# A change to a kernel

A Trainium2 kernel in raw Bass. Each change is traced through the code before it is run; then its result is given, and at the end why.

## The inputs

From the reference program:

~~~python
D_MODEL = 1024
BATCH = 1
SEQ = 256
DEPTH = 2
ATTN_HEADS = 8
HEAD_DIM = 64
ATTN_WIDTH = ATTN_HEADS * HEAD_DIM
LRU_BLOCKS = 8
LRU_BLOCK_W = 64
LRU_WIDTH = LRU_BLOCKS * LRU_BLOCK_W
MIX_WIDTH = ATTN_WIDTH + LRU_WIDTH
IN_COLS = 3 * ATTN_WIDTH + 2 * LRU_WIDTH
DILATED_PAIRS = ((128, 1), (512, 4), (2048, 16))
Q_BLOCK = 128
ROT_DIM = HEAD_DIM // 4
ROPE_THETA = 500000.0
ATTN_SCALE = 1.0 / math.sqrt(HEAD_DIM)
NEG_INF = -1e30
CONV_W = 4
LRU_C = 8.0
D_FF = 3584
N_EXPERTS = 8
TOP_K = 2
N_DENSE = (DEPTH + 1) // 2
N_MOE = DEPTH // 2
RMS_EPS = 1e-6
kernel_name = "hymba_dilated_rglru_moe_trunk"
_drawn_inputs = setup_inputs
def setup_inputs(seed: int = 0) -> dict:
    key = jax.random.key(seed)
    ks = jax.random.split(key, 26)
    f32 = jnp.float32
    def nrm(k, shape, fan_in):
        return jax.random.normal(k, shape, f32) * (fan_in ** -0.5)
    def gain(k, shape):
        return 1.0 + 0.02 * jax.random.normal(k, shape, f32)
    x = jax.random.normal(ks[0], (BATCH, SEQ, D_MODEL), f32)
    offset = jax.random.randint(ks[1], (BATCH, 1), 0, 4096, dtype=jnp.int32)
    positions = (offset + jnp.arange(SEQ, dtype=jnp.int32)[None, :]).astype(jnp.int32)
    u = jax.random.uniform(ks[2], (DEPTH, LRU_WIDTH), f32, 0.9, 0.999)
    a0 = u ** (1.0 / LRU_C)
    lru_lambda = jnp.log(a0) - jnp.log1p(-a0)
    return {
        "x": x,
        "positions": positions,
        "pre_mix_g": gain(ks[3], (DEPTH, D_MODEL)),
        "w_in": nrm(ks[4], (DEPTH, D_MODEL, IN_COLS), D_MODEL),
        "conv_w": nrm(ks[5], (DEPTH, CONV_W, LRU_WIDTH), CONV_W),
        "conv_b": 0.02 * jax.random.normal(ks[6], (DEPTH, LRU_WIDTH), f32),
        "w_rgate": nrm(ks[7], (DEPTH, LRU_BLOCKS, LRU_BLOCK_W, LRU_BLOCK_W), LRU_BLOCK_W),
        "b_rgate": 0.02 * jax.random.normal(ks[8], (DEPTH, LRU_WIDTH), f32),
        "w_igate": nrm(ks[9], (DEPTH, LRU_BLOCKS, LRU_BLOCK_W, LRU_BLOCK_W), LRU_BLOCK_W),
        "b_igate": 0.02 * jax.random.normal(ks[10], (DEPTH, LRU_WIDTH), f32),
        "lru_lambda": lru_lambda,
        "attn_out_g": gain(ks[11], (DEPTH, ATTN_WIDTH)),
        "lru_out_g": gain(ks[12], (DEPTH, LRU_WIDTH)),
        "w_out": nrm(ks[13], (DEPTH, MIX_WIDTH, D_MODEL), MIX_WIDTH),
        "post_mix_g": gain(ks[14], (DEPTH, D_MODEL)),
        "pre_ffn_g": gain(ks[15], (DEPTH, D_MODEL)),
        "post_ffn_g": gain(ks[16], (DEPTH, D_MODEL)),
        "dense_w_gate": nrm(ks[17], (N_DENSE, D_MODEL, D_FF), D_MODEL),
        "dense_w_up": nrm(ks[18], (N_DENSE, D_MODEL, D_FF), D_MODEL),
        "dense_w_down": nrm(ks[19], (N_DENSE, D_FF, D_MODEL), D_FF),
        "router_w": nrm(ks[20], (N_MOE, D_MODEL, N_EXPERTS), D_MODEL),
        "moe_w_gate": nrm(ks[21], (N_MOE, N_EXPERTS, D_MODEL, D_FF), D_MODEL),
        "moe_w_up": nrm(ks[22], (N_MOE, N_EXPERTS, D_MODEL, D_FF), D_MODEL),
        "moe_w_down": nrm(ks[23], (N_MOE, N_EXPERTS, D_FF, D_MODEL), D_FF),
    }
def setup_inputs(seed=0):
    import zlib
    import numpy as np
    out = dict(_drawn_inputs(seed))
    spreads = {}
    factors = {'b_rgate': 8.0, 'b_igate': 8.0}
    for name, (base, spread) in spreads.items():
        noise = np.random.default_rng([zlib.crc32(name.encode()), seed]).standard_normal(out[name].shape)
        drawn = base * np.exp(spread * noise) if base else spread * noise
        out[name] = __import__('jax').numpy.asarray(drawn.astype(out[name].dtype))
    for name, factor in factors.items():
        out[name] = (out[name] * factor).astype(out[name].dtype)
    return out
~~~

## The kernel

This version passes the check below. Parts that the changes do not touch are left out, as marked.

~~~python
from contextlib import ExitStack
import math
import numpy as np
import concourse.bass as bass
from concourse import mybir
F32 = mybir.dt.float32
F32R = mybir.dt.float32r
I32 = mybir.dt.int32
ALU = mybir.AluOpType
ACT = mybir.ActivationFunctionType
AX_X = mybir.AxisListType.X
P = 128
T = 256
TT = T // P
D = 1024
DK = D // P
# ... lines 17 to 29 left out
UCOLS = 2048
HCOLS = UCOLS // 2
RING = 7
AHEAD = 7
FC = UCOLS // DK
NCH = FF // FC
FPC = FC // P
# ... lines 37 to 47 left out
def dense_units():
    order = [("gate", 0), ("up", 0)]
    for c in range(1, NCH):
        order += [("gate", c), ("up", c), ("down", c - 1)]
    return order + [("down", NCH - 1)]
def expert_units():
    def two(kind, c):
        return [(kind, c, 0), (kind, c, 1)]
    order = two("gate", 0) + two("up", 0)
    for c in range(1, ENC):
        order += two("gate", c) + two("up", c) + two("down", c - 1)
    return order + two("down", ENC - 1)
# ... lines 60 to 62 left out
PRE = []
# ... lines 64 to 69 left out
assert NEU % RING == 0 and (2 * NEU) % AHEAD == 0
PRE_AT = {u: n for n, u in enumerate(PRE)}
# ... lines 72 to 75 left out
CONST_COLS = [("ident", P), ("tri", P), ("iota", P), ("mask", T), ("inv_freq", HALF),
              ("first", EXPERTS), ("chunk0", NCAND), ("cand_e", NCAND), ("nth", NEXTRA),
              ("row0", EXPERTS), ("row_gap", EXPERTS), ("last", EXPERTS)]
def columns(table):
    at, out = 0, {}
    for name, n in table:
        out[name] = (at, at + n)
        at += n
    return out, at
PAR, NPAR = columns(PARAM_COLS)
CON, NCON = columns(CONST_COLS)
def constants():
# ... lines 88 to 92 left out
    put("ident", p == np.arange(P)[None, :])
# ... lines 94 to 108 left out
PRE_MIX, ATTN, POST_MIX, PRE_FFN, POST_FFN = range(5)
STATS = [(0, PRE_MIX, _t) for _t in range(TT)]
for _l in range(LAYERS):
    STATS += [(_l, ATTN, _t) for _t in range(TT)]
    STATS += [(_l, w, _t) for _t in range(TT) for w in (POST_MIX, PRE_FFN)]
    STATS += [s for _t in range(TT) for s in ((_l, POST_FFN, _t), (_l + 1, PRE_MIX, _t)) if s[0] < LAYERS]
STAT_AT = {s: n for n, s in enumerate(STATS)}
def stat(layer, which, tt):
    return STAT_AT[layer, which, tt]
def build(nc, x, positions, consts, params, gains, attn_gains, gate_blocks, in_units, out_units,
          dense_gate, dense_up, dense_down, moe_gate, moe_up, moe_down, out):
    with ExitStack() as ctx:
        def sb(name, shape, dt=F32):
            return ctx.enter_context(nc.sbuf_tensor(name, shape, dt))
        def sem(name):
            return ctx.enter_context(nc.semaphore(name))
        ring = sb("ring", [P, RING, UCOLS])
        w_hi = sb("w_hi", [P, AHEAD, HCOLS], F32R)
        w_lo = sb("w_lo", [P, AHEAD, HCOLS], F32R)
# ... lines 128 to 139 left out
        act_hi = sb("act_hi", [P, 4, T], F32R)
        act_lo = sb("act_lo", [P, 4, T], F32R)
# ... lines 142 to 194 left out
        silu = flat(lru_a).rearrange("p (a c) -> p a c", a=2)
        prod = flat(lru_b).rearrange("p (a c) -> p a c", a=2)
# ... lines 197 to 200 left out
        gate_sum = flat(lru_d)[:, 0:FPC * T].rearrange("p (f t) -> p f t", f=FPC)
# ... lines 202 to 204 left out
        q_hi, k_hi = act_hi, act_lo
        q_lo, k_lo = (q_lo0[:, :, :], hT_lo[:, 0:2, :]), (k_lo0[:, :, :], hT_hi[:, 0:2, :])
        psum = ctx.enter_context(nc.psum_tensor("psum", [P, 8, 512], F32))
        ps = [psum[:, i, :] for i in range(8)]
        COMB_BANKS = (2, 3, 6, 7)
        SCORE_BANKS = (0, 4)
# ... lines 211 to 216 left out
        ident = cc("ident")
# ... lines 218 to 226 left out
        lo_ready = sem("lo_ready")
        half_done = sem("half_done")
# ... lines 229 to 265 left out
        probs_ready = sem("probs_ready")
        probs_tr = sem("probs_tr")
        probsT_ready = sem("probsT_ready")
        pv_done = sem("pv_done")
        o_ready = sem("o_ready")
        on_ready = sem("on_ready")
        o_tr = sem("o_tr")
        mixA_hi = sem("mixA_hi")
        mixA_ready = sem("mixA_ready")
        tile0_done = sem("tile0_done")
        x_updated = sem("x_updated")
        gate_copied = sem("gate_copied")
        up_copied = sem("up_copied")
        gate_summed = sem("gate_summed")
# ... lines 280 to 285 stand in the diff
        logitsT_copied = sem("logitsT_copied")
        logits_ready = sem("logits_ready")
        top_diff = sem("top_diff")
        exp_diff = sem("exp_diff")
        mask_ready = sem("mask_ready")
        slots_mm = sem("slots_mm")
        routed = sem("routed")
        pick_ready = sem("pick_ready")
        gathered = sem("gathered")
        rows_zero = sem("rows_zero")
        y_stored = sem("y_stored")
        dest_ready = sem("dest_ready")
        scattered = sem("scattered")
        rows_loaded = sem("rows_loaded")
# ... lines 300 to 322 left out
        def _(sync):
# ... lines 324 to 328 left out
            source = {"gate": dense_gate, "up": dense_up, "down": dense_down}
            for n, (kind, layer, i) in enumerate(PRE):
                if n >= RING:
                    sync.wait_ge(lo_ready, 2 * (n - RING + 1))
# ... lines 333 to 339 left out
            source_e = {"gate": moe_gate, "up": moe_up, "down": moe_down}
            def item_loads(item, expert, final=False):
                for n, (kind, c, i) in enumerate(EXPERT_UNITS):
                    sync.wait_ge(lo_ready, item * (2 * NEU) + 2 * (NPRE + n - RING + 1))
                    sync.dma_start(ring[:, (NPRE + n) % RING, :],
                                   source_e[kind][expert, 2 * c + i]).then_inc(unit_loaded[(NPRE + n) % RING], 16)
                    if (kind, c, i) == ("gate", 4, 0) and not final:
# ... lines 347 to 364 left out
        def _(pool):
            pool.wait_ge(std_ready, stat(0, PRE_FFN, TT - 1) + 1)
            pool.memset(flat(lru_g), 0.0).then_inc(rows_zero, 1)
            pool.wait_ge(std_ready, stat(1, PRE_FFN, TT - 1) + 1)
# ... lines 369 to 383 left out
        def _(pe):
            def product(dst, stationary, moving, start, stop):
                s_hi, s_lo = stationary
                m_hi, m_lo = moving
                pe.matmul(dst, s_hi, m_hi, start=start, stop=False)
                pe.matmul(dst, s_hi, m_lo, start=False, stop=False)
                return pe.matmul(dst, s_lo, m_hi, start=False, stop=stop)
            def warm(n, bank):
                for _ in range(n):
                    pe.matmul(ps[bank], ones[:, :], ones[:, :].unsqueeze(1).to_broadcast([P, 4, P]),
                              start=True, stop=True)
            def half_at(h):
                return w_hi[:, h % AHEAD, :], w_lo[:, h % AHEAD, :]
            def cols(w, lo, n, width):
                return lambda k: tuple(v[:, k * width + lo:k * width + lo + n] for v in w)
            def hT(k, a=0, b=T):
                return hT_hi[:, k, a:b], hT_lo[:, k, a:b]
            def turn_rows_of(n, tt):
                for half in range(2):
                    pe.wait_ge(hn_ready, 2 * (TT * n + tt) + half + 1)
                    for k in range(4):
                        kk = 4 * half + k
# ... lines 406 to 413 stand in the diff
                    pe.wait_ge(consts_loaded, 16)
# ... lines 415 to 420 stand in the diff
                warm(1 + (n == 0), 7)
            def norm_wait(layer, which, half, tt=TT - 1):
                pe.wait_ge(hT_ready, 4 * (2 * layer + (which == PRE_FFN)) + 2 * tt + half + 1)
            def channels(n, bank, layer=None):
                for s in range(2):
                    if layer is not None:
                        norm_wait(layer, PRE_MIX, s)
                    pe.wait_ge(lo_ready, 2 * n + s + 1)
                    for j in range(2):
                        w = cols(half_at(2 * n + s), j * P, P, FC)
                        for k in range(4):
                            mm = product(ps[bank + j][:, 0:T], w(k), hT(4 * s + k),
                                         start=(s == 0 and k == 0), stop=(s == 1 and k == 3))
                    mm.then_inc(half_done, 1)
            def tokens(n, bank, i, halves=(0, 1)):
                for s in halves:
                    pe.wait_ge(lo_ready, 2 * n + s + 1)
                    w = cols(half_at(2 * n + s), 0, EC, EC)
                    for tt in range(TT):
                        for k in range(2):
                            kk = 4 * i + 2 * s + k
                            mm = product(ps[bank + tt], hT(kk, tt * P, (tt + 1) * P), w(k),
                                         start=(kk == 0), stop=(kk == DK - 1))
                    mm.then_inc(half_done, 1)
            def mixer(layer):
                first = PRE_AT[("in", layer, 0)]
                norm_transposes(layer, PRE_MIX)
# ... lines 448 to 466 left out
                def turn_heads(half, bank):
                    pe.wait_ge(rot_ready, TT * (2 * layer + half + 1))
                    pe.wait_ge(qk_evac, 2 * layer + half + 1)
                    for t in range(4):
                        for tt in range(TT):
                            mm = pe.transpose(ps[bank + t // 2][:, (t % 2) * T + tt * P:(t % 2) * T + tt * P + P],
                                              qk[:, tt, half * AW + t * P:half * AW + (t + 1) * P], ident)
                    mm.then_inc(qk_tr, 1)
                def values(n, at, s, tt):
                    if tt == 0:
                        pe.wait_ge(lo_ready, 2 * n + s + 1)
                    w = cols(half_at(2 * n + s), 0, FC, FC)
                    for k in range(4):
                        mm = product(ps[2 + tt][:, at * FC:(at + 1) * FC], hT(4 * s + k, tt * P, (tt + 1) * P), w(k),
                                     start=(s == 0 and k == 0), stop=(s == 1 and k == 3))
                    if tt == TT - 1:
                        mm.then_inc(half_done, 1)
# ... lines 484 to 514 left out
                def turn(h):
# ... lines 516 to 518 left out
                    for b in range(3):
                        mm = pe.transpose(ps[1][:, b * P:(b + 1) * P], probs[:, h % 2, b * P:(b + 1) * P], ident)
# ... lines 521 to 533 left out
                def project(n, s, k, tiles=range(TT)):
                    if 0 in tiles:
                        pe.wait_ge(lo_ready, 2 * n + s + 1)
                    for tt in tiles:
                        for half in range(2):
                            w = cols(half_at(2 * n + s), half * 512, 512, D)(0)
                            mm = product(ps[2 + 2 * tt + half], hT(k, tt * P, (tt + 1) * P), w,
                                         start=(k == LJ), stop=(k == LJ - 1))
                    if TT - 1 in tiles:
                        mm.then_inc(half_done, 1)
# ... lines 544 to 569 left out
                def turn_out(tt):
                    pe.wait_ge(on_ready, TT * layer + tt + 1)
                    for k in range(LJ):
                        mm = pe.transpose(ps[tt][:, k * P:(k + 1) * P], o_at[:, tt, k * P:(k + 1) * P], ident)
# ... lines 574 to 583 left out
            def last_two(n):
                def piece(back, s, tt):
                    c, h = NCH - 1 - back, 2 * (n - back) + s
                    if tt == 0:
                        pe.wait_ge(act_ready, c + 1)
                        pe.wait_ge(lo_ready, h + 1)
                    f = FPC * (c % 2) + s
                    a = (act_hi[:, f, tt * P:(tt + 1) * P], act_lo[:, f, tt * P:(tt + 1) * P])
                    for half in range(2):
                        w = cols(half_at(h), half * 512, 512, D)(0)
                        mm = product(ps[2 + 2 * tt + half], a, w, start=False, stop=(back == 0 and s == 1))
                    return mm
                piece(1, 0, 0)
                piece(1, 1, 0)
                piece(1, 0, 1).then_inc(half_done, 1)
                piece(0, 0, 0)
                piece(0, 1, 0).then_inc(tile0_done, 1)
# ... lines 601 to 614 stand in the diff
                    if (kind, c) == ("down", NCH - 2):
                        continue
                    if (kind, c) == ("down", NCH - 1):
# ... lines 618 to 625 stand in the diff
                            for tt in range(TT):
                                a = (act_hi[:, f, tt * P:(tt + 1) * P], act_lo[:, f, tt * P:(tt + 1) * P])
                                for half in range(2):
                                    w = cols(half_at(2 * n + s), half * 512, 512, D)(0)
                                    mm = product(ps[2 + 2 * tt + half], a, w, start=(c == 0 and s == 0),
                                                 stop=False)
                        else:
                            for f in range(FPC):
                                w = cols(half_at(2 * n + s), f * P, P, FC)
                                for k in range(4):
                                    pe.matmul(ps[bank + f], w(k)[0], hT_both[:, 4 * s + k, :, :].rearrange("p a t -> p (a t)"),
                                              start=(s == 0 and k == 0), stop=False)
                                for k in range(4):
                                    mm = pe.matmul(ps[bank + f][:, 0:T], w(k)[1], hT_hi[:, 4 * s + k, :],
                                                   start=False, stop=(s == 1 and k == 3))
                        mm.then_inc(half_done, 1)
# ... lines 642 to 644 left out
            norm_transposes(1, PRE_FFN)
            for k in range(DK):
                if k % 4 == 0:
                    norm_wait(1, PRE_FFN, k // 4)
                mm = product(ps[4][0:EXPERTS, 0:T], (rw_hi[:, k, :], rw_lo[:, k, :]), hT(k),
# ... lines 650 to 652 left out
            for tt in range(TT):
                mm = pe.transpose(ps[5][:, tt * EXPERTS:(tt + 1) * EXPERTS],
                                  logitsT[0:EXPERTS, tt * P:(tt + 1) * P], ident[0:EXPERTS, 0:EXPERTS])
# ... lines 656 to 662 left out
            def gather(b, bank):
                for k in range(4):
                    for tt in range(TT):
                        mm = pe.matmul(ps[bank][:, k * C:(k + 1) * C],
# ... lines 667 to 669 left out
            def turn_rows(b, bank):
                for k in range(4):
                    mm = pe.transpose(ps[bank][:, k * C:(k + 1) * C], rows_in[:, (4 * b + k) * P:(4 * b + k + 1) * P],
                                      ident)
# ... lines 674 to 681 left out
            def expert_item(item, final):
                def turn_prod(c):
                    pe.wait_ge(prod_ready, item * ENC + (NCH + c + 1))
                    for f in range(ETC):
                        mm = pe.transpose(ps[6][:, f * C:(f + 1) * C], prod[:, c % 2, f * P:(f + 1) * P], ident)
                    mm.then_inc(prod_tr, 1)
                for n, (kind, c, i) in enumerate(EXPERT_UNITS):
                    if (kind, c) == ("gate", 0):
                        pe.wait_ge(tok_ready, item * 2 + (i + 1))
                    if (kind, c, i) == ("up", c, 0) and c >= 1:
                        turn_prod(c - 1)
                    if final and (kind, c, i) == ("down", 0, 1):
                        pe.wait_ge(pick_g_ready, 1)
                        for tt in range(TT):
                            mm = pe.transpose(ps[7][:, tt * P:(tt + 1) * P], pick_g[:, tt, :], ident)
                        mm.then_inc(pick_tr, 1)
                    if (kind, c, i) == ("down", ENC - 2, 1):
# ... lines 699 to 703 left out
                    if kind == "down" and i == 0:
                        pe.wait_ge(act_ready, item * ENC + (NCH + c + 1))
                    if final and (kind, c, i) == ("down", ENC - 1, 1):
                        h = 2 * (NPRE + n)
                        pe.wait_ge(lo_ready, item * (2 * NEU) + (h + 2))
                        for half in range(2):
                            for s in range(2):
                                f, at = 2 + s, slice((c % 2) * P, (c % 2 + 1) * P)
                                mm = product(ps[4 + half], (act_hi[:, f, at], act_lo[:, f, at]),
                                             cols(half_at(h + s), half * 512, 512, D)(0), start=False, stop=(s == 1))
                            if half == 0:
                                mm.then_inc(down0_done, 1)
                        mm.then_inc(half_done, 2)
                        continue
                    for s in range(2):
                        h = 2 * (NPRE + n) + s
                        pe.wait_ge(lo_ready, item * (2 * NEU) + (h + 1))
                        if kind == "down":
                            f = 2 * i + s
                            a = (act_hi[:, f, (c % 2) * P:(c % 2 + 1) * P], act_lo[:, f, (c % 2) * P:(c % 2 + 1) * P])
                            for half in range(2):
                                w = cols(half_at(h), half * 512, 512, D)(0)
                                mm = product(ps[4 + half], a, w, start=(c == 0 and f == 0),
                                             stop=(c == ENC - 1 and f == ETC - 1))
                        else:
                            w = cols(half_at(h), 0, EC, EC)
                            for k in range(2):
                                kk = 4 * i + 2 * s + k
                                mm = product(ps[2 * (c % 2) + (kind == "up")], hT(kk, 0, C), w(k),
                                             start=(kk == 0), stop=(kk == DK - 1))
                        mm.then_inc(half_done, 1)
# ... lines 735 to 739 left out
            for o, bank in enumerate(COMB_BANKS):
# ... lines 741 to 743 left out
                pe.matmul(ps[bank], pick_gT[:, tt * P:(tt + 1) * P],
                          ye[:, half * 512:(half + 1) * 512], start=True, stop=True).then_inc(comb_ready, 1)
        @block.scalar
        def _(act):
# ... lines 748 to 767 left out
            def split_hi(h, item=None):
                n = h // 2
                loaded, done = 16 * (n // RING + 1), h - AHEAD + 1
# ... lines 771 to 774 left out
                if h >= AHEAD:
                    act.wait_ge(half_done, done)
                act.activation(w_hi[:, h % AHEAD, :], ring[:, n % RING, (h % 2) * HCOLS:(h % 2 + 1) * HCOLS],
                               ACT.Copy).then_inc(hi_ready, 1)
            def keep_up(units, halves=AHEAD):
                while split_next[0] < 2 * units + halves:
                    split_hi(split_next[0])
                    split_next[0] += 1
# ... lines 783 to 792 left out
            def sumsq_x(n, tt):
# ... lines 794 to 796 left out
                    act.wait_ge(x_updated, TT * (n - 1) + tt + 1)
                sumsq(stat(n // 2, PRE_FFN if n % 2 else PRE_MIX, tt), xs[:, tt, :])
            def tokens_of(tt):
                return psum[:, 2 + 2 * tt:4 + 2 * tt, :].rearrange("p a b -> p (a b)")
            def norm_hi(n, tt):
                for half in range(2):
                    act.wait_ge(norm_tr, 4 * n + 2 * tt + half + 1)
                    act.activation(hT_hi[:, 4 * half:4 * half + 4, tt * P:(tt + 1) * P],
                                   ps[2 * tt + half].rearrange("p (k c) -> p k c", k=4),
                                   ACT.Copy).then_inc(hT_hi_ready, 1)
            def norm_site(n, layer, which, tile1_halves):
                floors = [epsR[:, layer, tt:tt + 1] if which == POST_MIX else None for tt in range(TT)]
                load_sqrt()
                act.wait_ge(tile0_done, n)
                if which == POST_MIX:
                    act.wait_ge(epsR_ready, layer + 1)
                sumsq(stat(layer, which, 0), tokens_of(0), floor=floors[0])
                sumsq_x(n, 0)
                act.wait_ge(half_done, tile1_halves)
                sumsq(stat(layer, which, 1), tokens_of(1), floor=floors[1])
                norm_hi(n, 0)
                sumsq_x(n, 1)
                norm_hi(n, 1)
            def small_functions():
                act.wait_ge(params_loaded, 16)
                a, b = PAR["router_w"]
                act.activation(rw_hi[:, :, :], par[:, a:b].rearrange("p (k e) -> p k e", k=DK),
                               ACT.Copy).then_inc(rw_hi_ready, 1)
                act.wait_ge(angles_ready, 1)
                act.activation(cs[:, :, :, :], small[:, 2:4, :, :], ACT.Sin).then_inc(cs_ready, 1)
                act.wait_ge(explam_ready, 1)
                act.activation(sp[:, 1, :], sp[:, 0, :], ACT.Exp, scale=-1.0).then_inc(explam_ready, 1)
            act.wait_ge(cleared, 1)
            def mixer(layer):
                first = PRE_AT[("in", layer, 0)]
# ... lines 832 to 841 left out
                for i in range(2):
                    act.wait_ge(half_done, 2 * (first + i + 1))
                    act.activation(u_pad[:, 2 * i:2 * i + 2, TAPS - 1:], psum[:, 2 * i:2 * i + 2, 0:T],
                                   ACT.Copy).then_inc(u_evac, 1)
# ... lines 846 to 848 left out
                for i in range(2):
                    act.wait_ge(half_done, 2 * (first + i + 3))
                    act.activation(lru_g[:, 2 * i:2 * i + 2, :], psum[:, 4 + 2 * i:6 + 2 * i, 0:T],
# ... lines 852 to 854 left out
                for j in range(LJ):
                    act.wait_ge(gates_mm, LJ * layer + j + 1)
                    bank = ps[j]
                    act.activation(lru_a[:, j, :], bank[:, 0:T], ACT.Sigmoid, bias=pc("b_rgate", layer * LJ + j))
                    act.activation(lru_b[:, j, :], bank[:, T:2 * T], ACT.Sigmoid,
# ... lines 860 to 876 left out
                def heads_hi(half, bank):
                    act.wait_ge(qk_tr, 2 * layer + half + 1)
                    for hi, b in ((q_hi, bank), (k_hi, bank + 1)):
                        act.activation(hi[:, 2 * half:2 * half + 2, :], ps[b].rearrange("p (a t) -> p a t", a=2),
                                       ACT.Copy).then_inc(qkT_hi_ready, 1)
                def values_out(half):
                    act.wait_ge(half_done, 2 * (first + 9 + half))
                    d = slice(half * FC, (half + 1) * FC)
                    act.activation(v_at[:, :, d], psum[:, 2:4, d], ACT.Copy).then_inc(v_evac, 1)
# ... lines 886 to 888 left out
                for h in range(HEADS):
# ... lines 890 to 896 left out
                    if h == 1:
                        keep_up(first + 8, AHEAD + 1)
# ... lines 899 to 905 left out
                    if h == 4:
                        keep_up(first + 9, AHEAD + 1)
# ... lines 908 to 915 left out
                for tt in range(TT):
                    act.wait_ge(o_tr, 2 * layer + tt + 1)
                    act.activation(hT_hi[:, 0:LJ, tt * P:(tt + 1) * P], ps[tt].rearrange("p (k c) -> p k c", k=LJ),
                                   ACT.Copy).then_inc(mixA_hi, 1)
                act.wait_ge(on_ready, TT * (layer + 1))
                load_pre_gain(2 * layer + 1)
                keep_up(first + 12)
                norm_site(2 * layer + 1, layer, POST_MIX, 2 * (first + 14))
                load_post_gain(2 * layer + 1)
                if layer + 1 < LAYERS:
                    load_pre_gain(2 * layer + 2)
                keep_up(first + 13)
                keep_up(first + 14)
            mixer(0)
            n0 = PRE_AT[("gate", 0, 0)]
            for n, (kind, c) in enumerate(DENSE_UNITS):
                if (kind, c) == ("gate", 2):
                    act.wait_ge(rows_zero, 1)
                    act.dma_start(x_rows.rearrange("(m c) d -> c m d", c=C),
# ... lines 935 to 946 stand in the diff
                if n + 2 < len(DENSE_UNITS):
# ... lines 948 to 958 stand in the diff
                                   ACT.Copy).then_inc(act_hi_ready, 1)
            norm_site(2, 0, POST_FFN, 2 * (n0 + len(DENSE_UNITS)))
            mixer(1)
            act.wait_ge(top_diff, 1)
            act.activation(top[:, 3, :], top[:, 2, :], ACT.Exp).then_inc(exp_diff, 1)
            def tok_hi(first):
                for b, bank in enumerate((7, 3)):
                    act.wait_ge(gathered, first + (b + 1))
                    act.activation(hT_hi[:, 4 * b:4 * b + 4, 0:C], ps[bank].rearrange("p (k c) -> p k c", k=4),
                                   ACT.Copy).then_inc(tok_hi_ready, 1)
            tok_hi(0)
            act.wait_ge(routed, 1)
            extras = act.value_load(extra_i[0:1, 0:1], min_val=0, max_val=NEXTRA)
            def expert_item(item, final):
                def turned_hi(c):
                    act.wait_ge(prod_tr, item * ENC + (c + 1))
                    act.activation(act_hi[:, :, (c % 2) * P:(c % 2 + 1) * P], ps[6].rearrange("p (f c) -> p f c", f=ETC),
                                   ACT.Copy).then_inc(act_hi_ready, 1)
                for n, (kind, c, i) in enumerate(EXPERT_UNITS):
                    if kind == "up" and i == 1:
                        act.wait_ge(half_done, item * (2 * NEU) + 2 * (NPRE + n + 1))
                        act.activation(silu[:, c % 2, :], ps[2 * (c % 2)], ACT.Silu).then_inc(silu_ready, 1)
                    if kind == "gate" and i == 1 and c >= 1:
                        turned_hi(c - 1)
                    if (kind, c, i) == ("down", ENC - 2, 0):
                        turned_hi(ENC - 1)
                    if final and (kind, c, i) == ("gate", 1, 0):
                        act.wait_ge(y_stored, item * 16 + 32)
                        act.activation(ssq[:, 0:1], eps[:, :], ACT.Copy).then_inc(y_all, 1)
                    if final and (kind, c, i) == ("down", 0, 1):
                        act.wait_ge(pick_tr, 1)
                        act.activation(pick_gT, ps[7][:, 0:T], ACT.Copy).then_inc(pick_gT_ready, 1)
                    if not final and (kind, c, i) == ("down", ENC - 1, 0):
                        tok_hi(item * 2 + 2)
                    if (kind, c, i) == ("down", ENC - 1, 1):
                        if final:
                            act.wait_ge(down0_done, 1)
                            act.activation(ye[:, 0:512], ps[4], ACT.Copy).then_inc(ye0_ready, 1)
                        else:
                            act.wait_ge(half_done, item * (2 * NEU) + 2 * (NPRE + NEU))
                            act.wait_ge(y_stored, item * 16 + 32)
                            act.activation(ye, psum[:, 4:6, :].rearrange("p a b -> p (a b)"),
                                           ACT.Copy).then_inc(ye_ready, 1)
                            act.wait_ge(ye_ready, item + 1)
                            act.dma_start(y_items[item], ye).then_inc(y_stored, 16)
                    for s in range(2):
                        h = 2 * (NPRE + n) + s + AHEAD
# ... lines 1006 to 1015 left out
        def _(dve):
# ... lines 1017 to 1022 left out
            def split_lo(h, item=None):
                ready = h + 1 if item is None else item * (2 * NEU) + (h + 1)
                dve.wait_ge(hi_ready, ready)
                dve.tensor_tensor(w_lo[:, h % AHEAD, :],
                                  ring[:, (h // 2) % RING, (h % 2) * HCOLS:(h % 2 + 1) * HCOLS],
                                  w_hi[:, h % AHEAD, :].bitcast(F32), ALU.subtract).then_inc(lo_ready, 1)
            def keep_up(units, halves=AHEAD):
                while split_next[0] < 2 * units + halves:
                    split_lo(split_next[0])
                    split_next[0] += 1
            def minus(dst, value, hi):
                return dve.tensor_tensor(dst, value, hi.bitcast(F32), ALU.subtract)
# ... lines 1035 to 1061 left out
            def router_lo():
                dve.wait_ge(rw_hi_ready, 1)
                a, b = PAR["router_w"]
                minus(rw_lo[:, :, :], par[:, a:b].rearrange("p (k e) -> p k e", k=DK), rw_hi[:, :, :])
# ... lines 1066 to 1091 left out
            def normalise(n, tt):
                r = stat(n // 2, PRE_FFN if n % 2 else PRE_MIX, tt)
# ... lines 1094 to 1101 left out
            def norm_lo(n, tt):
                for half in range(2):
                    dve.wait_ge(hT_hi_ready, 4 * n + 2 * tt + half + 1)
                    minus(hT_lo[:, 4 * half:4 * half + 4, tt * P:(tt + 1) * P],
                          ps[2 * tt + half].rearrange("p (k c) -> p k c", k=4),
                          hT_hi[:, 4 * half:4 * half + 4, tt * P:(tt + 1) * P]).then_inc(hT_ready, 1)
            def weighted(layer, which, tt):
                if tt == 0:
                    dve.wait_ge(gain_loaded, 16 * (2 * layer + (which == POST_FFN) + 1))
                dve.wait_ge(sumsq_ready, stat(layer, which, tt) + 1)
                link(dve.tensor_tensor(hn[:, tt, :], from_banks(tt), gain[:, 1, :], ALU.mult))
            def update(layer, which, tt):
                r = stat(layer, which, tt)
                factor(r)
                dve.scalar_tensor_tensor(out=xs[:, tt, :], in0=hn[:, tt, :], scalar=rstd[:, r:r + 1],
                                         in1=xs[:, tt, :], op0=ALU.mult, op1=ALU.add).then_inc(x_updated, 1)
            def norm_site(n, layer, which):
                weighted(layer, which, 0)
                update(layer, which, 0)
                normalise(n, 0)
                weighted(layer, which, 1)
                update(layer, which, 1)
                norm_lo(n, 0)
                normalise(n, 1)
                norm_lo(n, 1)
            def from_banks(tt):
                return psum[:, 2 + 2 * tt:4 + 2 * tt, :].rearrange("p a b -> p (a b)")
            def rotate(layer, half, tt):
                heads = qk[:, tt, half * AW:(half + 1) * AW].rearrange("p (h d) -> p h d", d=DH)
                rot = rot_at[:, tt, :, :, :]
                t1, t2 = heads[:, :, 0:HALF], heads[:, :, HALF:ROT]
                sin = cs[:, 0, tt, :].unsqueeze(1).to_broadcast([P, HEADS, HALF])
                cos = cs[:, 1, tt, :].unsqueeze(1).to_broadcast([P, HEADS, HALF])
                if half + tt > 0:
                    dve.wait_ge(rot_ready, TT * (2 * layer + half) + tt)
                dve.tensor_tensor(rot[:, 0, :, :], t1, cos, ALU.mult)
# ... lines 1138 to 1142 left out
            def mixer(layer):
                first = PRE_AT[("in", layer, 0)]
# ... lines 1145 to 1178 left out
                def heads_in(half):
                    dve.wait_ge(half_done, 2 * (first + 6 + 2 * half))
                    dve.tensor_copy(qk[:, :, half * AW:(half + 1) * AW],
                                    psum[:, 4 + 2 * half:6 + 2 * half, :]).then_inc(qk_evac, 1)
                    dve.wait_ge(qk_evac, 2 * layer + half + 1)
                def heads_lo(half, bank):
                    for i, (hi, lo, b) in enumerate(((q_hi, q_lo, bank), (k_hi, k_lo, bank + 1))):
                        t = slice(2 * half, 2 * half + 2)
                        dve.wait_ge(qkT_hi_ready, 4 * layer + 2 * half + i + 1)
                        minus(lo[half], ps[b].rearrange("p (a t) -> p a t", a=2), hi[:, t, :]).then_inc(qkT_ready, 1)
# ... lines 1189 to 1216 left out
                def mask_head(h):
# ... lines 1218 to 1220 left out
                    bank = ps[SCORE_BANKS[h % 2]]
                    for tt, c, of_mask in ((0, slice(0, P), cc("mask", P, T)), (1, slice(P, 3 * P), cc("mask"))):
                        ins = dve.tensor_tensor_reduce(masked[:, h % 2, c], bank[:, c], of_mask, -SCALE, -3 * SCALE * NEG,
# ... lines 1224 to 1230 left out
                for h in range(HEADS + 1):
# ... lines 1232 to 1234 left out
                    if h == 1:
                        dve.wait_ge(half_done, 2 * (first + 9) + 1)
# ... lines 1237 to 1247 left out
                    if h == 3:
                        keep_up(first + 8, AHEAD + 1)
                    if h == 4:
                        keep_up(first + 9)
                    if h == 5:
                        keep_up(first + 9, AHEAD + 1)
# ... lines 1254 to 1266 left out
                    if tt == 0:
                        dve.wait_ge(attn_g_loaded, 16 * (layer + 1))
                    dve.scalar_tensor_tensor(out=o_at[:, tt, :], in0=o_at[:, tt, :], scalar=rstd[:, r:r + 1],
                                             in1=attn_g, op0=ALU.mult, op1=ALU.mult).then_inc(on_ready, 1)
                for tt in range(TT):
                    dve.wait_ge(mixA_hi, 2 * layer + tt + 1)
                    minus(hT_lo[:, 0:LJ, tt * P:(tt + 1) * P], ps[tt].rearrange("p (k c) -> p k c", k=LJ),
                          hT_hi[:, 0:LJ, tt * P:(tt + 1) * P]).then_inc(mixA_ready, 1)
                keep_up(first + 11)
                keep_up(first + 12)
                norm_site(2 * layer + 1, layer, POST_MIX)
                if layer + 1 < LAYERS:
                    keep_up(first + 13)
                    keep_up(first + 14)
# ... lines 1281 to 1292 stand in the diff
                if n + 2 < len(DENSE_UNITS):
# ... lines 1294 to 1300 stand in the diff
            norm_site(2, 0, POST_FFN)
            mixer(1)
            dve.wait_ge(logitsT_ready, 1)
            dve.tensor_copy(logitsT[0:EXPERTS, :], ps[4][0:EXPERTS, 0:T]).then_inc(logitsT_copied, 1)
            dve.wait_ge(logits_ready, 1)
            logits = ps[5][:, 0:TT * EXPERTS].rearrange("p (t e) -> p t e", t=TT)
            def col(i):
                return top[:, i, :].unsqueeze(2).to_broadcast([P, TT, EXPERTS])
            def one_hot(logits, best, dst):
                link(dve.tensor_reduce(top[:, best, :], logits, AX_X, ALU.max))
                for tt in range(TT):
                    ins = dve.scalar_tensor_tensor(out=lg[:, 4, tt, :], in0=logits[:, tt, :],
                                                   scalar=top[:, best, tt:tt + 1], in1=cc("first"),
                                                   op0=ALU.is_equal, op1=ALU.mult)
# ... lines 1315 to 1334 left out
            def tok_lo(first):
                for b, bank in enumerate((7, 3)):
                    dve.wait_ge(tok_hi_ready, first + (b + 1))
                    minus(hT_lo[:, 4 * b:4 * b + 4, 0:C], ps[bank].rearrange("p (k c) -> p k c", k=4),
# ... lines 1339 to 1379 left out
            def expert_item(item, final):
                def turned_lo(c):
                    dve.wait_ge(act_hi_ready, item * ENC + (NCH + c + 1))
                    minus(act_lo[:, :, (c % 2) * P:(c % 2 + 1) * P], ps[6].rearrange("p (f c) -> p f c", f=ETC),
                          act_hi[:, :, (c % 2) * P:(c % 2 + 1) * P]).then_inc(act_ready, 1)
                for n, (kind, c, i) in enumerate(EXPERT_UNITS):
                    if kind == "up" and i == 1:
                        dve.wait_ge(silu_ready, item * ENC + (NCH + c + 1))
                        dve.tensor_tensor(prod[:, c % 2, :], silu[:, c % 2, :], ps[2 * (c % 2) + 1],
                                          ALU.mult).then_inc(prod_ready, 1)
                    if kind == "gate" and i == 1 and c >= 1:
                        turned_lo(c - 1)
                    if (kind, c, i) == ("down", ENC - 2, 0):
                        turned_lo(ENC - 1)
                    if final and (kind, c, i) == ("gate", 1, 0):
                        last_picks()
                    if final and kind == "gate" and (c == 3 or c == 5) and i == 0:
                        paired(c == 5)
                    if not final and (kind, c, i) == ("down", ENC - 1, 0):
                        tok_lo(item * 2 + 2)
                    if final and (kind, c, i) == ("down", ENC - 1, 1):
                        dve.wait_ge(half_done, item * (2 * NEU) + 2 * (NPRE + NEU))
                        dve.tensor_copy(ye[:, 512:1024], ps[5]).then_inc(ye1_ready, 1)
                    for s in range(2):
                        h = 2 * (NPRE + n) + s + AHEAD
# ... lines 1405 to 1424 left out
            for o, bank in enumerate(COMB_BANKS):
# ... lines 1426 to 1428 left out
                dve.tensor_tensor(dst, dst, ps[bank], ALU.add).then_inc(comb_added, 1)
# ... lines 1430 to 1438 left out
def kernel(**inputs):
# ... lines 1440 to 1449 left out
    def columns_in_units(w):
        n, _, cols = w.shape
        return keep(w.reshape(n, DK, P, cols // FC, FC).transpose(0, 3, 2, 1, 4).reshape(n, cols // FC, P, UCOLS))
# ... lines 1453 to 1455 left out
    def columns_in_half_units(w):
        n, _, cols = w.shape
        w = w.reshape(n, 2, 4, P, cols // EC, EC).transpose(0, 4, 1, 3, 2, 5)
        return keep(w.reshape(n, 2 * cols // EC, P, UCOLS))
# ... lines 1460 to 1489 left out
~~~

## The check

Each version is built for the chip and then run in the instruction-level simulator with its race detector on. The run must end, and the outputs must be finite and agree with the reference within bounds. A version can fail by a data race, a semaphore race, a deadlock, NaN or inf, wrong values, a read of memory that it has not written, or a refusal by the build. The simulator fills memory that was never written with NaN and refuses most reads of bytes that still belong to an earlier tile.

## Change 1, to the kernel above

~~~diff
--- before.py
+++ after.py
@@ -280,6 +280,7 @@
         silu_ready = sem("silu_ready")
         prod_ready = sem("prod_ready")
         prod_tr = sem("prod_tr")
+        prod0_tr = sem("prod0_tr")
         act_hi_ready = sem("act_hi_ready")
         act_ready = sem("act_ready")
         logitsT_ready = sem("logitsT_ready")
@@ -406,8 +407,7 @@
                         mm = pe.transpose(ps[2 * tt + half][:, k * P:(k + 1) * P],
                                           hn[:, tt, kk * P:(kk + 1) * P], ident)
                     mm.then_inc(norm_tr, 1)
-            def norm_transposes(layer, which):
-                n = 2 * layer + (which == PRE_FFN)
+            def norm_head(n):
                 if n == 0:
                     pe.wait_ge(cleared, 2)
                     warm(5, 6)
@@ -415,6 +415,9 @@
                 else:
                     warm(3, 6)
                 turn_rows_of(n, 0)
+            def norm_transposes(layer, which):
+                n = 2 * layer + (which == PRE_FFN)
+                norm_head(n)
                 if n > 0:
                     warm(4, 7)
                 turn_rows_of(n, 1)
@@ -601,14 +604,45 @@
                 piece(1, 1, 1).then_inc(half_done, 1)
                 piece(0, 0, 1).then_inc(half_done, 1)
                 piece(0, 1, 1).then_inc(half_done, 1)
+            def first_chunk():
+                n0 = PRE_AT[("gate", 0, 0)]
+                norm_head(1)
+                for tt in range(TT):
+                    for h in range(4):
+                        if h < 2:
+                            norm_wait(0, PRE_FFN, h, tt)
+                        if tt == 0:
+                            pe.wait_ge(lo_ready, 2 * n0 + h + 1)
+                            if h == 3:
+                                turn_rows_of(1, 1)
+                        s, bank = h % 2, (0 if h < 2 else 6)
+                        w = cols(half_at(2 * n0 + h), 0, FC, FC)
+                        for k in range(4):
+                            mm = product(ps[bank + tt][:, 0:FC], hT(4 * s + k, tt * P, (tt + 1) * P), w(k),
+                                         start=(s == 0 and k == 0), stop=(s == 1 and k == 3))
+                        if tt == TT - 1:
+                            mm.then_inc(half_done, 1)
+            def turn_first_chunk():
+                pe.wait_ge(prod_ready, 1)
+                for f in range(FPC):
+                    for tt in range(TT):
+                        at = f * T + tt * P
+                        mm = pe.transpose(ps[2][:, at:at + P], prod[:, 0, tt * FC + f * P:tt * FC + (f + 1) * P], ident)
+                mm.then_inc(prod0_tr, 1)
             def dense():
-                norm_transposes(0, PRE_FFN)
+                first_chunk()
                 for n, (kind, c) in enumerate(DENSE_UNITS):
+                    if c == 0 and kind != "down":
+                        continue
                     n += PRE_AT[("gate", 0, 0)]
                     bank = 6 if kind == "up" else 0
-                    if kind == "gate" and c >= 1:
-                        pe.wait_ge(gate_summed, c)
-                    if kind == "up" and c >= 1:
+                    if kind == "gate" and c == 1:
+                        pe.wait_ge(silu_ready, 1)
+                    if kind == "gate" and c >= 2:
+                        pe.wait_ge(gate_summed, c - 1)
+                    if kind == "up" and c == 1:
+                        turn_first_chunk()
+                    if kind == "up":
                         pe.wait_ge(prod_ready, c)
                     if kind == "down" and c < NCH - 2:
                         pe.wait_ge(act_ready, c + 1)
@@ -618,8 +652,6 @@
                         last_two(n)
                         continue
                     for s in range(2):
-                        if (kind, c) == ("gate", 0):
-                            norm_wait(0, PRE_FFN, s)
                         pe.wait_ge(lo_ready, 2 * n + s + 1)
                         if kind == "down":
                             f = FPC * (c % 2) + s
@@ -935,12 +967,19 @@
                                   flat(lru_g).unsqueeze(1).to_broadcast([P, NITEM + 1, D])).then_inc(y_stored, 16)
                     act.dma_start(y_rows[(EXPERTS - 1) * C:, :].rearrange("(m c) d -> c m d", c=C),
                                   flat(lru_g).unsqueeze(1).to_broadcast([P, NEXTRA + 1, D])).then_inc(y_stored, 16)
-                if kind == "gate":
+                if (kind, c) == ("gate", 0):
+                    act.wait_ge(half_done, 2 * (n0 + 1))
+                    act.activation(silu[:, 0, :].rearrange("p (t f) -> p t f", t=TT), psum[:, 0:2, 0:FC],
+                                   ACT.Silu).then_inc(silu_ready, 1)
+                if kind == "gate" and c >= 1:
                     act.wait_ge(half_done, 2 * (n0 + n + 1))
-                    if c >= 1:
-                        act.wait_ge(silu_ready, c)
+                    act.wait_ge(silu_ready, c)
                     act.activation(gate_sum, psum[:, 0:2, T:2 * T], ACT.Copy).then_inc(gate_copied, 1)
-                if kind == "up":
+                if (kind, c) == ("gate", 1):
+                    act.wait_ge(prod0_tr, 1)
+                    act.activation(act_hi[:, 0:FPC, :], ps[2].rearrange("p (f t) -> p f t", f=FPC),
+                                   ACT.Copy).then_inc(act_hi_ready, 1)
+                if kind == "up" and c >= 1:
                     act.wait_ge(half_done, 2 * (n0 + n + 1))
                     act.activation(prod[:, c % 2, :].rearrange("p (f t) -> p f t", f=FPC), psum[:, 6:8, T:2 * T],
                                    ACT.Copy).then_inc(up_copied, 1)
@@ -948,11 +987,11 @@
                     keep_up(n0 + n + 1)
                 elif n + 2 == len(DENSE_UNITS):
                     keep_up(n0 + n, AHEAD + 1)
-                if kind == "gate":
-                    act.wait_ge(gate_summed, c + 1)
+                if kind == "gate" and c >= 1:
+                    act.wait_ge(gate_summed, c)
                     act.activation(silu[:, c % 2, :].rearrange("p (f t) -> p f t", f=FPC), gate_sum,
                                    ACT.Silu).then_inc(silu_ready, 1)
-                if kind == "up":
+                if kind == "up" and c >= 1:
                     act.wait_ge(prod_ready, c + 1)
                     act.activation(act_hi[:, FPC * (c % 2):FPC * (c % 2 + 1), :],
                                    prod[:, c % 2, :].rearrange("p (f t) -> p f t", f=FPC),
@@ -1281,12 +1320,22 @@
             mixer(0)
             n0 = PRE_AT[("gate", 0, 0)]
             for n, (kind, c) in enumerate(DENSE_UNITS):
-                if kind == "gate":
-                    dve.wait_ge(gate_copied, c + 1)
+                if (kind, c) == ("up", 0):
+                    dve.wait_ge(half_done, 2 * (n0 + 2))
+                    dve.wait_ge(silu_ready, 1)
+                    dve.tensor_tensor(prod[:, 0, :].rearrange("p (t f) -> p t f", t=TT),
+                                      silu[:, 0, :].rearrange("p (t f) -> p t f", t=TT), psum[:, 6:8, 0:FC],
+                                      ALU.mult).then_inc(prod_ready, 1)
+                if kind == "gate" and c >= 1:
+                    dve.wait_ge(gate_copied, c)
                     dve.tensor_tensor(gate_sum, gate_sum, psum[:, 0:2, 0:T], ALU.add).then_inc(gate_summed, 1)
-                if kind == "up":
+                if (kind, c) == ("gate", 1):
+                    dve.wait_ge(act_hi_ready, 1)
+                    minus(act_lo[:, 0:FPC, :], ps[2].rearrange("p (f t) -> p f t", f=FPC),
+                          act_hi[:, 0:FPC, :]).then_inc(act_ready, 1)
+                if kind == "up" and c >= 1:
                     two = [v[:, c % 2, :].rearrange("p (f t) -> p f t", f=FPC) for v in (prod, silu)]
-                    dve.wait_ge(up_copied, c + 1)
+                    dve.wait_ge(up_copied, c)
                     link(dve.tensor_tensor(two[0], two[0], psum[:, 6:8, 0:T], ALU.add))
                     dve.wait_ge(silu_ready, c + 1)
                     dve.tensor_tensor(two[0], two[0], two[1], ALU.mult).then_inc(prod_ready, 1)
@@ -1294,7 +1343,7 @@
                     keep_up(n0 + n + 1)
                 elif n + 2 == len(DENSE_UNITS):
                     keep_up(n0 + n, AHEAD + 1)
-                if kind == "up":
+                if kind == "up" and c >= 1:
                     f = slice(FPC * (c % 2), FPC * (c % 2 + 1))
                     dve.wait_ge(act_hi_ready, c + 1)
                     minus(act_lo[:, f, :], two[0], act_hi[:, f, :]).then_inc(act_ready, 1)
~~~

### Trace

1. The hunks in order:
- Semaphores: `prod0_tr` is added.
- PE norm helpers: `norm_head(n)` is cut out of `norm_transposes` (warm in bank 6, then `turn_rows_of(n, 0)` into banks 0 and 1).
- PE dense: `first_chunk` computes gate 0 and up 0 with tokens as stationary operand, into banks 0, 1 (gate) and 6, 7 (up), columns 0:256. `turn_first_chunk` transposes `prod` slot 0 into bank 2. The waits on `gate_summed` and `silu_ready` are renumbered and the `norm_wait` in the dense loop goes.
- ACT dense: `Silu` straight from banks 0, 1 for chunk 0; `act_hi` slots 0:2 from bank 2 under ("gate", 1); later chunks guarded by `c >= 1`.
- DVE dense: `prod` slot 0 from `silu` and banks 6, 7; `act_lo` slots 0:2 from bank 2; counts shifted.

2. Constants. `FC = UCOLS // DK` = 2048/8 = 256, `FPC` = 2, `TT` = 2, `AHEAD` = 7, and `NCH` = 3584/256 = 14. The mixer has 2560/256 = 10 input units. Its output matrix, 1024 by 1024 in units of 128 by 2048, gives 4 more. `norm_site(2 * layer + 1, layer, POST_MIX, 2 * (first + 14))` agrees that the mixer ends at unit `first + 14`. The list `PRE` itself is left out. The dense units can only follow the mixer, and `keep_up(first + 14)` followed by `keep_up(n0 + n + 1)` at n = 0 fits `n0 = first + 14`. With `first` = 0, `n0` = 14; a larger `n0 - first` would only make the waits in step 4 harder.

3. `norm_head(1)`: `warm(3, 6)`, then `turn_rows_of(1, 0)`, two groups incrementing `norm_tr` to 5 and 6. ACT `norm_hi(1, 0)` waits `4 * n + 2 * tt + half + 1` = 5 and 6, and DVE `norm_lo(1, 0)` takes `hT_ready` to 5 and 6. Does `first_chunk` at tt = 0, h = 0 overwrite bank 0 while it is read? It waits `norm_wait(0, PRE_FFN, 0, 0)`, that is `hT_ready >= 5`, whose increment sits on the last reader of bank 0. Bank 1 is first rewritten at tt = 1, after `hT_ready >= 7`. Closed.

4. `first_chunk`, tt = 0, by hand, with `pe.wait_ge(lo_ready, 2 * n0 + h + 1)`:
- h = 0: `lo_ready >= 29`.
- h = 1: `hT_ready >= 6`, `lo_ready >= 30`.
- h = 2: `lo_ready >= 31`.
- h = 3: `lo_ready >= 32`, and only after that wait `turn_rows_of(1, 1)`.

The old code issued both transposes of the norm before any dense `lo_ready` wait. Can `lo_ready` reach 32 before tile 1 is turned?

5. DVE order in `mixer(0)`: `keep_up(first + 11)`, `keep_up(first + 12)`, `norm_site(2 * layer + 1, layer, POST_MIX)`, and only then `keep_up(first + 13)`. The loop is `while split_next[0] < 2 * units + halves`; with units 12 and halves 7 the bound is 31. So halves 0 to 30 are split and `lo_ready` stands at 31. Half 31, the one for h = 3, belongs to `keep_up(first + 13)`, whose bound is 33.

6. Does DVE get through `norm_site(1, ...)` without PE? Its last call is `norm_lo(n, 1)`, which waits `hT_hi_ready >= 4 + 2 + 0 + 1` = 7. That increment comes from ACT `norm_hi(1, 1)`, which waits `norm_tr >= 7`. The seventh `norm_tr` increment is the last transpose of the first half in `turn_rows_of(1, 1)`, behind PE's `lo_ready >= 32`.

7. Does ACT offer another way? ACT runs `keep_up(first + 12)`, then `norm_site`, then `keep_up(first + 13)`; its `split_hi(31)` also comes after `norm_hi(n, 1)`. `hi_ready` therefore stops at 31 too. Both `norm_site` bodies contain no split. Part of `normalise` (lines 1094 to 1101) and lines just before the final `keep_up` calls are left out. A split to 32 in the latter would make the printed `keep_up(first + 12)` empty, and nothing printed points to one.

8. The cycle: PE at `lo_ready >= 32` → DVE `split_lo(31)`, queued behind `norm_lo(1, 1)` → `hT_hi_ready >= 7` → ACT `norm_hi(1, 1)` → `norm_tr >= 7` → PE `turn_rows_of(1, 1)`, queued behind the wait. The Trainium skill's PSUM page states that the ScalarE and VectorE queues are strict FIFO, and its TensorE page lets only LDWEIGHTS move ahead of in-flight MATMULs, so no transpose gets round the wait. The data for half 31 may well be in the ring, and its buffer is free at `half_done >= 25`, which `norm_site`'s own wait of 28 exceeds; the missing piece is issue order alone.

9. Could step 8 be off by one? `lo_ready` counts one per half: `split_lo(h)` waits `hi_ready >= h + 1`, and `channels` uses half s of unit n after `2 * n + s + 1`. Unit 15, s = 1 is half 31, count 32. h = 2 passes at exactly 31 and h = 3 misses by one. The miss holds on every schedule.

10. Remaining places, briefly.
- PE chunk 1: gate into banks 0, 1 waits `silu_ready >= 1`, on ACT's read of both banks. Up into banks 6, 7 waits `prod_ready >= 1`, on DVE's read. Closed.
- Bank 2: `turn_first_chunk` follows `hT_ready >= 8`, so tile 1's readers are done. The down 0 product with `start` in bank 2 waits `act_ready >= 1`, on DVE's read. Closed.
- Layout: `prod` column `tt*FC + f*P` goes to bank 2 column `f*T + tt*P`, matching `"p (f t)"`. Closed.
- Counts: `prod_ready`, `silu_ready`, `act_hi_ready` and `act_ready` still total 1 + 13 = 14 = `NCH`, as the experts expect. `gate_copied` and `gate_summed` total 13, and their printed waits are shifted by one. Closed.
- Operands: each new VectorE instruction reads at most one tensor from PSUM (`silu` with banks 6:8, bank 2 with `act_hi`). Closed.

11. Weighing. The later stages of chunk 0 hold together on paper, but they are not reached. The `lo_ready >= 32` wait ahead of tile 1's transposes closes a cycle through PE, DVE and ACT on every schedule, in the first layer's feed-forward norm. The only reservation is an unseen earlier split. The forecast is a deadlock.

Verdict before the run: it deadlocks (chance of passing: 5 in 100).

### Result

The version deadlocked.

~~~text
DeadlockException: Deadlock detected!
simulate(): machine quiescent with 15 timeline(s) still parked — deadlock:
  Core 0: ACT waits for PE, PE waits for DVE, DVE waits for ACT.
  The program has branches, so an instruction said to be still to come may never run.
  Core 0: ACT is stuck at I-5816 (Activation, kernel.py:836): norm_tr (Sem123) is 6 and must be >= 7. PE I-1720 (Matmult, kernel.py:407) would add 1
~~~

## Trying a fix

Step 8 found it: ACT's wait in the message, norm_tr at 6 against 7, is norm_hi(1, 1), and PE I-1720 at line 407 is the transpose in turn_rows_of(1, 1). The transposes must precede the lo_ready wait for half 31.

~~~diff
--- before.py
+++ after.py
@@ -613,7 +613,7 @@
                             norm_wait(0, PRE_FFN, h, tt)
                         if tt == 0:
-                            pe.wait_ge(lo_ready, 2 * n0 + h + 1)
                             if h == 3:
                                 turn_rows_of(1, 1)
+                            pe.wait_ge(lo_ready, 2 * n0 + h + 1)
                         s, bank = h % 2, (0 if h < 2 else 6)
                         w = cols(half_at(2 * n0 + h), 0, FC, FC)
~~~

PE now reaches the tile 1 transposes with lo_ready at 31, which keep_up(first + 12) supplies. They touch banks 2 and 3 only, so the open group in bank 6 survives. ACT and DVE then finish the norm and split half 31, whose buffer needs half_done 25 of the 28 present. The new risk is a fault in the later chunk 0 stages, never run before; their counts and bank handovers hold on paper. Chance of passing: 88 in 100.

The patched version passed the check.

The run confirms that the one reordered wait removes the deadlock and that the later chunk 0 stages pass; the patched version was not run on a chip. The patch cures the fault, adds no order elsewhere and keeps PE's order of transposes and products. The h = 3 product of tile 0 still cannot start until DVE has left the norm, since the printed code splits half 31 only after it. That `lo_ready` stands at 31 follows from the bound of `keep_up(first + 12)` with `first` = 0, if no left-out line splits further; that h = 3 asks for 32 rests on `n0` = 14. Both `first` and `n0` were inferred without the left-out `PRE` list.

## Why change 1 failed

The rule comes from the code and the message: a wait must not stand ahead of the instruction on which its own increment depends. Before the change, `norm_transposes` issued both tiles' transposes before any dense `lo_ready` wait, and that order protected these lines. A chip would hang too: the Trainium skill's page on debugging hangs lists an unsatisfiable set of semaphore waits as a cause.

The trace in hindsight. The forecast was right, and by the true cause. Step 5 decided it, with 31 splits against the 32 that step 4 asks for; steps 6 to 8 closed the cycle. Step 1 calls PE's wait on `silu_ready` renumbered, where the diff adds it as a new wait; the forecast does not rest on that. Two steps rested on left-out lines: step 2 inferred `n0` = 14 without the `PRE` list, and step 7 allowed an unseen earlier split. The deadlock settles that no split of half 31 came early enough. Step 10's later chunk 0 checks were not all reached in the failing run; the patched version keeps those lines and passed.

To carry over. When a change moves one engine's instructions behind a semaphore wait, count how far the producing engine gets before it itself needs those instructions; here a prefetch bound one half short of the wait closed a cycle.
